# A change to a kernel

A Trainium2 kernel in raw Bass. Each change is traced through the code before it is run; then its result is given, and at the end why.

## The inputs

From the reference program:

~~~python
D_MODEL = 1024
BATCH = 1
SEQ = 512
DEPTH = 2
GRID_W = 64
CTX_LEN = 256
N_EVEN = (DEPTH + 1) // 2
N_ODD = DEPTH // 2
HEAD_DIM = 64
ATTN_HEADS = (D_MODEL // 2) // HEAD_DIM
ATTN_KV_HEADS = ATTN_HEADS // 4
ATTN_GROUP = ATTN_HEADS // ATTN_KV_HEADS
WINDOW = 128
ATTN_BLOCK = 128
ROPE_BASE = 10000.0
HGRN_EXPAND = 128
HGRN_WIDTH = D_MODEL // 2
HGRN_HEADS = HGRN_WIDTH // HGRN_EXPAND
HGRN_DK = HGRN_EXPAND
HGRN_DV = HGRN_EXPAND
CHUNK = 64
RET_HEADS = 4
RET_DK = D_MODEL // RET_HEADS
RET_DV = 2 * RET_DK
RET_BASE = 10000.0
FFN_HIDDEN = -(-8 * D_MODEL // (3 * 256)) * 256
A_Q = ATTN_HEADS * HEAD_DIM
A_KV = ATTN_KV_HEADS * HEAD_DIM
EVEN_PARTS = (('a_q', A_Q), ('a_k', A_KV), ('a_v', A_KV), ('b_q', HGRN_WIDTH), ('b_ff', HGRN_WIDTH),
              ('b_fb', HGRN_WIDTH), ('b_i', HGRN_WIDTH), ('b_g', HGRN_WIDTH))
EVEN_IN = A_Q + 2 * A_KV + 5 * HGRN_WIDTH
EVEN_OUT = A_Q + HGRN_HEADS * HGRN_DV
ODD_OUT = RET_HEADS * RET_DV
EPS = 1e-6
def setup_inputs(seed=0):
    out = dict(first_inputs(seed))
    for name, value in second_inputs(seed + 1).items():
        if name != "x":
            out[name + "_2"] = value
    return out
def setup_inputs(seed=0):
    import zlib
    import numpy as np
    out = dict(_drawn_inputs(seed))
    spreads = {}
    factors = {'norm_g': 3.002,
     'attn_qk_norm_g': 8.0,
     'attn_sink': 8.0,
     'hgrn_out_norm_g': 8.0,
     'hgrn_lb': 8.0,
     'conv_dw_b_2': 11.458,
     'conv_ln_b_2': 20.404,
     'diff_lambda_k2_2': 11.322,
     'post_mix_w_2': 4.056,
     'pre_mlp_w_2': 3.759,
     'post_mlp_w_2': 4.194,
     'conv_ln_w_2': 7.074,
     'diff_lambda_k1_2': 3.797,
     'diff_subln_w_2': 5.852,
     'delta_norm_w_2': 8.0}
    for name, (base, spread) in spreads.items():
        noise = np.random.default_rng([zlib.crc32(name.encode()), seed]).standard_normal(out[name].shape)
        drawn = base * np.exp(spread * noise) if base else spread * noise
        out[name] = jnp.asarray(drawn.astype(out[name].dtype))
    for name, factor in factors.items():
        out[name] = (out[name] * factor).astype(out[name].dtype)
    return out
~~~

## The kernel

This version passes the check below. Parts that the changes do not touch are left out, as marked.

~~~python
from contextlib import ExitStack
import math
import numpy as np
import concourse.bass as bass
from concourse import mybir
ALU = mybir.AluOpType
ACT = mybir.ActivationFunctionType
AXX = mybir.AxisListType.X
F32 = mybir.dt.float32
F32R = mybir.dt.float32r
F16, BF16 = mybir.dt.float16, mybir.dt.bfloat16
U32 = mybir.dt.uint32
P = 128
D = 1024
KD = D // P
CTX, SEQ = 256, 512
T = CTX + SEQ
LAT = slice(CTX, T)
GRID_W = 64
HID = 2816
EVEN_IN = 3328
ODD_DK, ODD_DV, ODD_H = 256, 512, 4
HD = 64
CH = 64
D_FF = 4096
CONV_CH, DIFF_W, DELTA_W = 256, 384, 384
CONV_K = 31
# ... lines 28 to 30 left out
GW = 256
# ... lines 32 to 39 left out
IDENT0, ONES0, BD0 = C0, C0 + P, C0 + 2 * P
# ... lines 41 to 69 left out
def constants():
# ... lines 71 to 108 left out
    at, off = {}, 0
    for n in names:
        c[n] = np.asarray(c[n])
        at[n] = (off, c[n].shape[1])
        off += c[n].shape[1]
    table = np.concatenate([c[n].astype(np.int32).view(np.float32) if n.startswith("tri_") else
# ... lines 115 to 125 left out
    def wait(self, n=None):
# ... lines 127 to 135 left out
class Core:
# ... lines 137 to 148 left out
        self.ps = nc.alloc_psum_tensor("banks", [P, 8, 512], F32)
        self.ring_ready = [nc.alloc_semaphore(f"ring_ready{s}") for s in range(SLOTS)]
        self.ring_count = [0] * SLOTS
        self.table = nc.inline_tensor(table, "tables").ap()
        self.at = at
        self.sets = [[nc.alloc_semaphore(f"stage{r}_{n}") for n in range(SET)] for r in range(3)]
        self.stages = 0
    def sb(self, first, width, rows=P):
        if isinstance(first, int):
            lo, _, part = [p for p in self.parts if p[0] <= first < p[1]][0]
            return part[0:rows, first - lo:first - lo + width]
        return self.parts[2][2][:, bass.ds(first - C0, width)]
# ... lines 161 to 169 left out
    def ident(self):
        return self.sb(IDENT0, P)
# ... lines 172 to 175 left out
    def const(self, name):
        o, w = self.at[name]
        return self.table[:, o:o + w]
    def slot(self, s):
# ... lines 180 to 185 stand in the diff
            last = self.sets[(r + 2) % 3]
            self.nc.sync.sem_clear(range(last[0].num, last[0].num + self.used))
        self.used = n
        self.stages += 1
        return self.sets[r][:n]
# ... lines 191 to 194 left out
class Dense:
    def __init__(self, core, w, rhs, k_tiles, groups, col, segs, finish, split=False, widths=None):
        self.core, self.rhs, self.groups, self.col, self.segs, self.finish = core, rhs, groups, col, segs, finish
# ... lines 198 to 200 left out
        self.chunks = [(c * KD, min(k_tiles, (c + 1) * KD)) for c in range(n)]
        self.body = 4 if n % 2 else 2
# ... lines 203 to 208 stand in the diff
        core, C = self.core, len(self.chunks)
        j, c = divmod(u, C)
# ... lines 211 to 224 left out
    def first_high(self, act, u=0):
# ... lines 226 to 230 left out
    def run(self, name, after=None, before=None, side=None):
        core, nc, C, B, G, K = self.core, self.core.nc, len(self.chunks), self.body, self.groups, self.K
        units, finish = G * C, self.finish
        releases = sum(finish.releases)
        early = before.SEMS if before is not None else 0
        beside = side.SEMS if side is not None else 0
        sems = core.sems(11 + early + finish.SEMS + beside)
# ... lines 238 to 248 left out
        free = [even_free, odd_free]
        fly = self.split and not self.once
        preloaded = self.base is not None
        lo, width = min(s[0] for s in self.segs), sum(s[1] for s in self.segs)
# ... lines 253 to 328 left out
        with nc.Block() as block:
# ... lines 330 to 348 left out
            def _(pe):
# ... lines 350 to 410 left out
                def two_groups():
                    lag = before.LAG
                    for k in range(K + lag):
# ... lines 414 to 416 left out
                        if k == K + lag - 1:
                            before.squares_complete(pe)
# ... lines 419 to 424 stand in the diff
                        two_groups()
                    for j in range(2 if paired else 0, B):
                        group(0, j, True)
                    if side is not None:
                        for i in range(1, G // B):
                            for j in range(B):
                                group(i, j)
                    else:
                        rounds(pe, G // B - 1, lambda i: [group(i + 1, j) for j in range(B)])
                else:
# ... lines 435 to 440 stand in the diff
                    before.gpsimd(pool)
# ... lines 442 to 522 left out
class Finish:
    SEMS = 0
    scalar = vector = None
    after_scalar = False
    releases = (0, 0)
    def takes(self, j):
        return True, True
class ResidualSum(Finish):
    SEMS = 2
    def __init__(self, core, nc, gate, segs, home):
        self.releases = (0, 1)
        lo, w = min(s[0] for s in segs), sum(s[1] for s in segs)
# ... lines 535 to 540 left out
        def vector(dve, g, j, f, banks, free, gates):
            for n, (s, sw) in enumerate(segs):
                x = core.stream((g * 2 + f) * T + s, sw)
                ins = nc.vector.scalar_tensor_tensor(out=x, in0=banks[n], scalar=core.col(gate + (g * 2 + f) * 2 + n),
# ... lines 545 to 561 left out
        self.releases = (0, 1)
# ... lines 563 to 582 left out
        self.releases = (2, 0)
# ... lines 584 to 592 left out
        self.releases = (0, 1)
# ... lines 594 to 600 left out
        self.releases = (0, 1)
# ... lines 602 to 611 left out
class Swiglu(Finish):
    def __init__(self, core, nc, dst, segs):
        self.releases = (1, 0)
        def tile(g, j, f):
            return dst + ((g - j % 2) + f) * T
        def scalar(act, g, j, f, banks, half, free, done):
            for n, (lo, w) in enumerate(segs):
                ins = nc.scalar.activation(core.sb(tile(g, j, f) + lo, w), banks[n], ACT.Silu)
            ins.then_inc(free, 1)
        def vector(dve, g, j, f, banks, free, gates):
            dve.wait_ge(gates, g + f + 2)
            for n, (lo, w) in enumerate(segs):
                o = core.sb(tile(g, j, f) + lo, w)
                ins = nc.vector.tensor_tensor(o, o, banks[n], ALU.mult)
# ... lines 626 to 630 left out
    at = lambda t, r, n, c0=0, cw=P: core.sb(T0 + t * P + c0, cw)[r:r + n]
# ... lines 632 to 661 left out
     mod3_in, rows_summed, rows_copied, mods_turned, bias_added, squared, square_used) = core.sems(18)
# ... lines 663 to 780 left out
class Modulation:
    SEMS = 4
    OPS = 8
    def __init__(self, core, nc, mod_w, first, groups, slots, sums, halves_at):
        self.core, self.nc, self.mod_w, self.first, self.groups = core, nc, mod_w, first, groups
        self.slots, self.sums, self.halves_at = slots, sums, halves_at
        self.before, self.opens = None, False
# ... lines 788 to 797 left out
    def reduced_at(self, j):
        ends = [max(at for at in range(len(self.halves_at)) if 2 * q + 1 in self.halves(at)) + 1
                for q in range(self.groups)]
        return [q for q in range(self.groups) if ends[q] + 1 - ends[q] % 2 == j]
    def load(self, sp, at):
        S = len(self.slots)
# ... lines 804 to 812 left out
    def vector(self, dve, at):
        core, nc = self.core, self.nc
        for m in self.halves(at):
            q, h = divmod(m, 2)
            S = len(self.slots)
# ... lines 818 to 820 left out
            for k in range(4):
                for n in range(2):
                    c = core.col(COND0 + 2 * (4 * h + k) + n)
                    op = self.OPS * m + 2 * k + n
                    if h == 0 and k == 0:
                        ins = nc.vector.tensor_scalar(self.sum(q, n), self.slot(m)[:, k], c, None, ALU.mult)
                    else:
                        dve.wait_ge(self.step, op - 1)
                        ins = nc.vector.scalar_tensor_tensor(out=self.sum(q, n), in0=self.slot(m)[:, k], scalar=c,
                                                             in1=self.sum(q, n), op0=ALU.mult, op1=ALU.add)
                    ins.then_inc(self.step, 1)
    def scalar(self, act, at):
        return
    def column(self, c, n=1):
        return self.core.ps[:, 7, CTX + c:CTX + c + n]
    def tensor(self, pe, j):
# ... lines 837 to 843 stand in the diff
                    mm = nc.tensor.matmul(self.column(q * 8 + 2 * t + n), self.sum(q, n)[:, t * P:(t + 1) * P],
                                          core.sb(ONES0, 1), start=self.opens and q + t + n == 0, stop=True,
# ... lines 846 to 852 stand in the diff
        return
    def finish(self, dve):
        core, nc = self.core, self.nc
        dve.wait_ge(self.reduced, self.groups)
        w = 4 * self.groups
        b = core.sb(PV0 + P + self.first * 4, w).rearrange("p (q n) -> p q n", n=1).broadcast_to([P, w, 2])
# ... lines 859 to 865 stand in the diff
    N, ROWS = 5, 10
    def __init__(self, core, nc, mod):
        self.core, self.nc, self.mod = core, nc, mod
        mod.opens = True
        self.tiles = [core.u(t) for t in range(self.N)]
# ... lines 871 to 876 stand in the diff
        self.vtok = core.u(5)
        self.wmask = core.sb(TW0, 3 * P)
        self.ident16 = core.sb(TW0 + 3 * P, P // 2).bitcast(BF16)
        self.mask16 = core.sb(TW0 + 4 * P, 3 * P // 2).bitcast(BF16)
# ... lines 881 to 887 stand in the diff
        eng.wait_ge(self.free[g % 2], 4 + g // 2 * 4 + 4)
    def load(self, sp, at):
        core = self.core
# ... lines 891 to 898 stand in the diff
            sp.dma_start(self.sin, core.const("sinA")).then_inc(self.tables_in, 16)
            self.swap(sp, 0)
            self.swap(sp, 1)
        if at == 10:
            for m in range(2, self.N):
                sp.wait_ge(self.roped, m - 1)
                self.swap(sp, m)
            sp.wait_ge(self.roped, self.N)
            k = self.tiles[4]
            for half in range(2):
                sp.dma_start(self.kdup[1][half * HD:(half + 1) * HD], k[HD:P]).then_inc(self.kdup_in, 16)
            sp.wait_ge(self.kdup_in, 32)
            sp.dma_start(k[HD:P], k[0:HD]).then_inc(self.kdup_in, 16)
    def swap(self, sp, m):
        x, o, w = self.tiles[m], self.other[m % 2], HD // 2
        for b in range(0, P, HD):
            sp.dma_start(o[b:b + w], x[b + w:b + HD, LAT]).then_inc(self.swapped[m % 2], 16)
            sp.dma_start(o[b + w:b + HD], x[b:b + w, LAT]).then_inc(self.swapped[m % 2], 16)
    def load_last(self, sp, low_done, units):
        sp.wait_ge(low_done, units)
        sp.dma_start(self.wmask, self.core.const("wmask")).then_inc(self.mask_in, 16)
    def scalar(self, act, at):
        core, nc = self.core, self.nc
        for m in self.SQUARES.get(at, ()):
            self.evacuated(act, m // 2)
            if m >= 2:
                act.wait_ge(self.square_used, m - 1)
# ... lines 926 to 931 stand in the diff
        for m in self.COPIES.get(at, ()):
            gain = core.col(PV0 + ROW_QKG + (m == 4))
            act.wait_ge(self.spread, m + 1)
            if m:
                act.wait_ge(self.scaled, m)
            for part, src in ((LAT, core.ps[:, 6, :]), (slice(0, CTX), core.ps[:, 7, 0:CTX])):
                nc.scalar.activation(self.back[:, part], src, ACT.Copy, scale=gain).then_inc(self.copied, 1)
        if at == 10:
            act.wait_ge(self.v_turned, 1)
            nc.scalar.activation(self.vtok[:, 0:SEQ], core.ps[:, 6, :], ACT.Copy)
            nc.scalar.activation(self.vtok[:, SEQ:T], core.ps[:, 7, 0:CTX], ACT.Copy)
# ... lines 943 to 948 stand in the diff
        self.mod.vector(dve, at)
    def sums(self, pe, m):
        core, nc = self.core, self.nc
        pe.wait_ge(self.squared, m + 1)
        place = core.sb(WINDOW0 + 2 * (5 - m), self.ROWS)
        nc.tensor.matmul(core.ps[0:self.ROWS, 6, :], place, self.sq[m % 2][:, LAT], start=(m == 0), stop=(m == self.N - 1))
        nc.tensor.matmul(core.ps[0:self.ROWS, 7, 0:CTX], place, self.sq[m % 2][:, 0:CTX], start=False,
                         stop=(m == self.N - 1), skip_group_check=True).then_inc(self.square_used, 1)
    def spreads(self, pe, m):
        core, nc = self.core, self.nc
        if m == 0:
            pe.wait_ge(self.rstd_done, 1)
# ... lines 961 to 969 stand in the diff
            pe.wait_ge(self.rooted, 2)
        if j == 7:
            pe.wait_ge(self.copied, 4)
        if j == 9:
            pe.wait_ge(self.copied, 2 * self.N)
        self.mod.tensor(pe, j)
        if j in self.SPREADS:
# ... lines 977 to 982 stand in the diff
            self.spreads(pe, self.SPREADS_LATE[j])
        if j == 9:
            pe.wait_ge(self.copied, 2 * self.N)
            for t in range(6):
                mm = nc.tensor.transpose(core.ps[:, 6 + t // 4, (t % 4) * P:(t % 4 + 1) * P],
                                         self.vtok[:, t * P:(t + 1) * P], core.ident())
            mm.then_inc(self.v_turned, 1)
    def gpsimd(self, pool):
        core, nc = self.core, self.nc
        for m, x in enumerate(self.tiles):
            pool.wait_ge(self.copied, 2 * m + 2)
            nc.gpsimd.tensor_tensor(x, x, self.back, ALU.mult).then_inc(self.scaled, 1)
        pool.wait_ge(self.tables_in, 32)
        for m, x in enumerate(self.tiles):
            o = self.other[m % 2]
            pool.wait_ge(self.swapped[m % 2], 64 * (m // 2 + 1))
            nc.gpsimd.tensor_tensor(x[:, LAT], x[:, LAT], self.cos, ALU.mult).then_inc(self.turned, 1)
            nc.gpsimd.tensor_tensor(o, o, self.sin, ALU.mult).then_inc(self.turned, 1)
# ... lines 1001 to 1007 left out
class Home:
    def __init__(self, core, wide):
        self.core, self.wide, self.quarters = core, wide, 6 if wide else 4
# ... lines 1011 to 1019 left out
    def rows(self, n):
        return self.core.sb(ROWS0 + n * P, P, self.quarters)
    def row_sums(self, nc, bank, squares, start=True, stop=True):
# ... lines 1023 to 1027 left out
    def spread(self, nc, n, places):
# ... lines 1029 to 1036 left out
    def table(self, nc):
        nc.scalar.activation(self.core.sb(ROWS0 + 3 * P, 1), self.core.col(ONE), ACT.Sqrt)
class ShiftNorm:
    SEMS = 13
    POOL = (1, 4)
    paired = False
    def __init__(self, core, nc, segs, gain, shift, scale, home, own=False):
        self.core, self.nc, self.segs, self.gain, self.shift, self.scale = core, nc, segs, gain, shift, scale
        self.home, self.own = home, own
        self.lo, self.w = min(s[0] for s in segs), sum(s[1] for s in segs)
# ... lines 1047 to 1054 left out
    def back(self, n):
        return self.core.ps[:, 2 + 4 * n, 0:self.segs[n][1]]
# ... lines 1057 to 1063 left out
    def scalar_first(self, act):
        if self.own:
            for k in range(KD):
                if k >= 4:
                    act.wait_ge(self.square_used, max(1, k - 4))
                self.nc.scalar.activation(self.whole(self.ring[k % 4]), self.whole(self.core.x(k)),
                                          ACT.Square).then_inc(self.squared, 1)
        self.home.table(self.nc)
    def vector_first(self, dve):
        nc, core = self.nc, self.core
# ... lines 1074 to 1077 left out
        if self.own:
            total = self.whole(self.home.total)
            for k in range(1, KD):
                dve.wait_ge(self.squared, k + 1)
                if k > 1:
                    dve.wait_ge(self.square_used, k - 1)
                nc.vector.tensor_tensor(total, total if k > 1 else self.whole(self.ring[0]), self.whole(self.ring[k % 4]),
                                        ALU.add).then_inc(self.square_used, 1)
    def tensor(self, pe):
# ... lines 1087 to 1096 stand in the diff
        self.home.root(nc, 0, 3).then_inc(self.std_done, 1)
        for k in range(KD):
            act.wait_ge(self.scaled, k + 1)
            r = self.ring[k % 4]
            for n, (s, sw) in enumerate(self.segs):
                ins = nc.scalar.activation(core.h(k)[:, s:s + sw], r[:, s:s + sw], ACT.Identity, bias=self.shifts(n, k),
                                           scale=1.0)
            ins.then_inc(self.high, 1)
            if k in self.POOL:
                for n, (s, sw) in enumerate(self.segs):
                    ins = nc.scalar.activation(r[:, s:s + sw], r[:, s:s + sw], ACT.Identity, bias=self.shifts(n, k), scale=1.0)
                ins.then_inc(self.shifted, 1)
    def lower(self, dve, k):
        core = self.core
        dve.wait_ge(self.high, k + 1)
        for n, (s, sw) in enumerate(self.segs):
            ins = self.nc.vector.scalar_tensor_tensor(out=core.h(k, 1)[:, s:s + sw], in0=self.ring[k % 4][:, s:s + sw],
# ... lines 1114 to 1116 left out
    def vector(self, dve):
        core, nc = self.core, self.nc
# ... lines 1119 to 1122 left out
        for k in range(KD):
            if k >= 4:
                self.ready(dve, k - 4)
            for n, (s, sw) in enumerate(self.segs):
                ins = nc.vector.scalar_tensor_tensor(out=self.ring[k % 4][:, s:s + sw], in0=core.x(k)[:, s:s + sw],
# ... lines 1128 to 1138 left out
class PlainNorm:
    SEMS = 16
    POOL = (1, 3, 5)
    LAG = 2
    def __init__(self, core, nc, gain, home, post=None):
        self.core, self.nc, self.gain, self.home, self.post = core, nc, gain, home, post
# ... lines 1145 to 1150 left out
    def keep(self, dve):
        dve.wait_ge(self.spread, 1)
# ... lines 1153 to 1165 left out
    def scalar_first(self, act):
        self.home.table(self.nc)
    def vector_first(self, dve):
        return
# ... lines 1170 to 1179 stand in the diff
    def squares_complete(self, pe):
        pe.wait_ge(self.sq_used, KD)
        self.home.row_sums(self.nc, 7, self.home.total).then_inc(self.summed, 1)
    def back(self, pe):
        pe.wait_ge(self.rstd_done, 1)
        self.home.spread(self.nc, 1, self.places(6)).then_inc(self.spread, 1)
    def scalar(self, act):
        core, nc = self.core, self.nc
# ... lines 1188 to 1206 left out
        core = self.core
# ... lines 1208 to 1224 left out
        core, nc = self.core, self.nc
# ... lines 1226 to 1248 left out
    def gpsimd(self, pool):
        if self.post:
            for k in self.POOL:
                pool.wait_ge(self.scaled, k + 1)
                self.nc.gpsimd.tensor_tensor(self.x(k), self.x(k), self.post[1](k)[:, LAT], ALU.add).then_inc(self.pool_moved, 1)
def final_stage(core, nc, home, w, y, out):
    (summed, std_done, rstd_done, spread, scaled, moved, turned, copied, stored) = core.sems(9)
    tok = core.sb(U0, 4 * D).rearrange("p (t d) -> p t d", t=4)
    with nc.Block() as block:
# ... lines 1258 to 1265 stand in the diff
                    b = (0, 1, 2, 3, 5, 6, 7, 0)[4 * half + t]
                    if half and t == 3:
                        pe.wait_ge(copied, 1)
                    for q in range(4):
                        mm = nc.tensor.transpose(core.ps[:, b, q * P:(q + 1) * P],
                                                 core.x(half * 4 + q)[:, CTX + t * P:CTX + (t + 1) * P], core.ident())
                    mm.then_inc(turned, 1)
        @block.scalar
        def _(act):
            home.table(nc)
            act.wait_ge(summed, 1)
            home.root(nc, 0, 5).then_inc(std_done, 1)
            for n in range(8):
                half, t = divmod(n, 4)
                act.wait_ge(turned, n + 1)
                nc.scalar.activation(tok[:, t, half * 512:half * 512 + 512], core.ps[:, (0, 1, 2, 3, 5, 6, 7, 0)[n], :],
                                     ACT.Copy).then_inc(copied, 1)
# ... lines 1283 to 1299 left out
def group_norm(core, nc, name, groups, ones, count, segs, eps, then=None, scratch=T0):
    lo, w = min(s[0] for s in segs), sum(s[1] for s in segs)
    sq = [core.sb(scratch + b * T, T) for b in range(4)]
    std = [core.sb(scratch + (4 + b) * T, T) for b in range(2)]
    squared, square_used, summed, std_done, rstd_done, scaled, first_high = core.sems(7)
# ... lines 1305 to 1307 left out
    with nc.Block() as block:
# ... lines 1309 to 1349 left out
        def _(dve):
            for g, grp in enumerate(groups):
# ... lines 1352 to 1355 left out
                dve.wait_ge(rstd_done, (g + 1) * ns)
                for src, out, gain, mul in grp:
                    nc.vector.scalar_tensor_tensor(out=out[:, lo:lo + w], in0=src[:, lo:lo + w],
                                                   scalar=core.col(gain), in1=std[g % 2][:, lo:lo + w],
                                                   op0=ALU.mult, op1=ALU.mult).then_inc(scaled, 1)
            if then is not None:
                dve.wait_ge(first_high, 1)
                then.first_low(dve)
        @block.gpsimd
        def _(pool):
            for m, (g, q, (src, out, gain, mul)) in enumerate(items):
                if mul is not None:
                    pool.wait_ge(scaled, m + 1)
                    nc.gpsimd.tensor_tensor(out[:, lo:lo + w], out[:, lo:lo + w], mul[:, lo:lo + w], ALU.mult)
def head_norm(core, nc, name, items, pairs, count, segs, eps, then=None, scratch=T0):
    lo, w = min(s[0] for s in segs), sum(s[1] for s in segs)
    N, R, ns = len(items), 2 if pairs else 1, len(segs)
# ... lines 1373 to 1387 stand in the diff
    with nc.Block() as block:
# ... lines 1389 to 1395 stand in the diff
        def _(act):
            for m, (src, out, gain, mul) in enumerate(items):
                if m >= 4:
# ... lines 1399 to 1404 stand in the diff
            if then is not None:
                then.first_high(act).then_inc(first_high, 1)
        @block.tensor
        def _(pe):
            for m in range(N):
                pe.wait_ge(squared, m + 1)
                for n, (s, sw) in enumerate(segs):
                    mm = nc.tensor.matmul(sums(n), place(m), sq[m % 4][:, s:s + sw], start=(m == 0), stop=(m == N - 1))
                mm.then_inc(square_used, 1)
            for _ in range(4):
                nc.tensor.matmul(core.ps[:, 7, :], core.sb(ONES0, P), core.x(0)[:, LAT], start=True, stop=True)
            pe.wait_ge(rstd_done, ns)
            if pairs:
                pe.wait_ge(table_in, 16)
            for m in range(N):
# ... lines 1420 to 1429 stand in the diff
                nc.vector.reciprocal(r, r).then_inc(rstd_done, 1)
            if then is not None:
                dve.wait_ge(first_high, 1)
                then.first_low(dve)
            for m, (src, out, gain, mul) in enumerate(items):
                dve.wait_ge(spread, m + 1)
                for n, (s, sw) in enumerate(segs):
                    ins = nc.vector.scalar_tensor_tensor(out=out[:, s:s + sw], in0=src[:, s:s + sw], scalar=core.col(gain),
                                                         in1=back(m, n), op0=ALU.mult, op1=ALU.mult)
                ins.then_inc(scaled, 1)
        @block.gpsimd
        def _(pool):
            for m, (src, out, gain, mul) in enumerate(items):
                if mul is not None:
                    pool.wait_ge(scaled, m + 1)
                    nc.gpsimd.tensor_tensor(out[:, lo:lo + w], out[:, lo:lo + w], mul[:, lo:lo + w], ALU.mult)
def window_stage(core, nc, tiles, kdup, vtok, ident16, mask16):
    steps = [(p, i) for p in range(4) for i in range(6)]
    N = len(steps)
# ... lines 1449 to 1482 left out
    with nc.Block() as block:
        @block.tensor
        def _(pe):
            def scores(s):
# ... lines 1487 to 1491 left out
                bank = lambda b, a, w: core.ps[:, (s % 2) * 3 + b, a:a + w]
# ... lines 1493 to 1610 left out
def gla_stage(core, nc, name):
    NCH = T // CH
    orders = [list(range(NCH)), list(range(CTX // CH - 1, -1, -1)) + list(range(NCH - 1, CTX // CH - 1, -1))]
# ... lines 1614 to 1619 left out
    S = core.sb(o, NCH * P); o += NCH * P
# ... lines 1621 to 1634 left out
    turned = flat[:, 0:T]
# ... lines 1636 to 1848 left out
    both = [(0, CTX), (CTX, SEQ)]
# ... lines 1850 to 1853 left out
class OddHeads(Dense):
# ... lines 1855 to 1864 left out
        core, s = self.core, u % SLOTS
        cols = self.col(0, u)
        sp.dma_start(core.slot(s)[:, 0:KD, 0:GW], self.w[:, 0:KD, cols:cols + GW]).then_inc(core.ring_ready[s], 16)
    def run_heads(self, out0, following, before):
        core, nc, N = self.core, self.core.nc, self.UNITS
# ... lines 1870 to 1872 left out
        sems = core.sems(28 + before.SEMS)
# ... lines 1874 to 1880 left out
        bank = lambda u, f, seg: core.ps[:, 4 * seg + (u % 2) * 2 + f, 0:(SEQ, CTX)[seg]]
# ... lines 1882 to 1885 left out
        tail = out0 + 16 * SEQ
# ... lines 1887 to 1899 left out
        sq, total, std = [spare(0), spare(1)], spare(2), spare(3)
# ... lines 1901 to 2183 left out
def odd_mixer(core, nc, a, lat, heads, following, before, home):
    OUT0 = U0 + 12 * T
    view = lambda n: core.sb(OUT0 + n * SEQ - CTX, T)
    m = M0 + 96
# ... lines 2188 to 2193 stand in the diff
def lat_view(core, t):
    return core.sb(U0 + t * SEQ - CTX, T)
IN2_ORDER = (0, 1, 6, 7, 8, 9, 10, 12, 11, 2, 3, 4, 5)
class Convolutions:
    SEMS = 22
    LOADS = 16 * 5
    PAD = CONV_K // 2
# ... lines 2201 to 2204 left out
    def __init__(self, core, nc, l, a, pl):
        self.core, self.nc, self.l, self.a, self.pl = core, nc, l, a, pl
        o = U0 + 26 * SEQ
        self.hb = [core.sb(o + q * 544, SEQ + 2 * self.PAD) for q in range(2)]; o += 2 * 544
        self.tmp = [core.sb(o + n * SEQ, SEQ) for n in range(2)]; o += 2 * SEQ
        self.table = o; o += 6 * P
# ... lines 2211 to 2217 stand in the diff
        self.deep = [(t, q) for t in range(1, CONV_K) for q in range(2)]
        self.deep_at = 0
    def take(self, sems, free):
        (self.table_in, self.pads, self.gated, self.glu, self.deep_first, self.deep_tap, self.short_first, self.short_tap,
         self.silu_done, self.squared, self.square_used, self.rooted, self.inverted, self.spread, self.scaled,
         self.ln_summed, self.centred, self.ln_squared, self.normed, self.gate_pe, self.gate_dve, self.gate_act) = sems
        self.free = free
    def evacuated(self, eng, t):
        at = IN2_ORDER.index(t // 2)
        eng.wait_ge(self.free[at % 2], 2 + at // 2 * 2 + t % 2 + 1)
# ... lines 2228 to 2232 left out
        return self.core.ps[0:12, 5, :]
    def back(self, m):
# ... lines 2235 to 2241 stand in the diff
                sp.dma_start(dst, self.a[n][self.l].rearrange("a b -> (a b)").partition_broadcast(P)).then_inc(self.table_in, 16)
    def scalar(self, act, at):
        core, nc, l = self.core, self.nc, self.l
        if at == 2:
# ... lines 2246 to 2248 left out
            act.wait_ge(self.pads, 1)
            for q in range(2):
                act.wait_ge(self.glu, q + 1)
                nc.scalar.activation(self.cv[q], self.hb[q][:, 0:SEQ], ACT.Identity, bias=core.col(PV0 + ROW_DWB + 2 * l + q),
                                     scale=self.weight(0, q)).then_inc(self.deep_first, 1)
        if at in self.SHORT:
# ... lines 2255 to 2311 left out
        core, nc, pl = self.core, self.nc, self.pl
# ... lines 2313 to 2339 left out
    def vector(self, dve, at):
        core, nc, l = self.core, self.nc, self.l
        self.gate_vector(dve, at)
# ... lines 2343 to 2350 stand in the diff
                dve.wait_ge(self.gated, q + 1)
                nc.vector.tensor_tensor(self.hb[q][:, self.PAD:self.PAD + SEQ], u2(core, q), u2(core, 2 + q),
                                        ALU.mult).then_inc(self.glu, 1)
            dve.wait_ge(self.glu, 2)
            dve.wait_ge(self.pads, 1)
        if at in self.SHORT:
# ... lines 2357 to 2370 left out
        for _ in range(self.DEEP.get(at, 0)):
# ... lines 2372 to 2399 left out
    def tensor(self, pe, j):
        core, nc = self.core, self.nc
# ... lines 2402 to 2422 left out
        if j == 9:
            pe.wait_ge(self.deep_tap, len(self.deep))
            for q in range(2):
                mm = nc.tensor.matmul(core.ps[:, 4, :], core.sb(ONES0, P), self.cv[q], start=(q == 0), stop=(q == 1))
            mm.then_inc(self.ln_summed, 1)
        if j == 11:
            for q in range(2):
                pe.wait_ge(self.ln_squared, q + 1)
                mm = nc.tensor.matmul(core.ps[:, 4, :], core.sb(ONES0, P), self.sq[q], start=(q == 0), stop=(q == 1))
            mm.then_inc(self.ln_summed, 1)
        for m in self.SPREADS.get(j, ()):
            if m == 0:
                pe.wait_ge(self.table_in, self.LOADS)
# ... lines 2436 to 2442 stand in the diff
    def load_last(self, sp, low_done, units):
# ... lines 2444 to 2459 left out
        self.gl, self.nbge, self.sp, self.r = [core.sb(M0 + n * 48, 48) for n in range(4)]
# ... lines 2461 to 2465 left out
        for _ in range(2):
# ... lines 2467 to 2469 left out
        self.at = [take(SEQ), take(SEQ)]
# ... lines 2471 to 2479 left out
        self.both = [u2(core, 2), u2(core, 3)]
# ... lines 2481 to 2483 left out
def turn_stage(core, nc, a, l, pl):
    loads_in, turned = core.sems(2)
    dst = lambda b: (pl.kt if b < 3 else pl.vt).rearrange("p (c n) -> p c n", n=DELTA_W)[:, :, (b % 3) * P:(b % 3 + 1) * P]
    bank = lambda b: core.ps[:, b, :].rearrange("p (c n) -> p c n", n=P)
# ... lines 2488 to 2515 left out
def mixer_stage(core, nc, a, l, pl):
    LV, H, DD = 7, 6, 32
# ... lines 2518 to 2524 left out
     subtracted, turned, turned_copied, weighted, out_done, chain_s) = core.sems(48)
# ... lines 2526 to 2560 left out
    N = len(steps)
# ... lines 2562 to 2568 left out
    with nc.Block() as block:
        @block.tensor
        def _(pe):
# ... lines 2572 to 2723 left out
            for b in range(3):
                for q in range(4):
# ... lines 2726 to 2735 stand in the diff
                    if h < H and lv:
                        turn(h, lv, 0)
                    if h < H:
                        pairs(h, lv)
                    if h < H and lv:
# ... lines 2741 to 2750 stand in the diff
                act.wait_ge(prep_in, 4 * h + d + 1)
                nc.scalar.activation(pl.run[d]["qg"][h % 3][half(h)], prep_bank[half(h)], ACT.Exp).then_inc(row_read, 1)
# ... lines 2753 to 2911 left out
        def _(dve):
# ... lines 2913 to 2957 left out
                nc.vector.tensor_scalar(R["at"][h % 3], R["d"], 0.0, None, ALU.min).then_inc(low_done, 1)
# ... lines 2959 to 3014 left out
            for b in range(3):
                ins = nc.vector.tensor_copy(pl.vt_diff.rearrange("p (q c) -> p q c", c=DIFF_W)[:, :, b * P:(b + 1) * P],
# ... lines 3017 to 3074 left out
def second_layer(core, nc, a, l, lat, plain, into, following, home, before, y):
    view = lambda t: lat_view(core, t)
    y_view = lambda k: core.sb(Y0 - CTX + k * SEQ, T)
    y_at = lambda g, f: Y0 - CTX + g * 2 * SEQ + f * SEQ
# ... lines 3079 to 3085 left out
    head_norm(core, nc, "sub_dn", [(view(4 + t), view(4 + t), SUBG, None) for t in range(3)] +
              [(view(19 + t), view(19 + t), PV0 + ROW_DN + l, view(22 + t)) for t in range(3)],
# ... lines 3088 to 3096 stand in the diff
        following.third = True
    down.run(f"ff2_{l}", after=following)
# ... lines 3099 to 3102 left out
def build(nc, a, y):
    table, at = constants()
    core = Core(nc, table, at)
    ctx_seg, lat_seg = (0, CTX), (CTX, SEQ)
    both, lat = [lat_seg, ctx_seg], [lat_seg]
# ... lines 3108 to 3114 left out
    def ffn1(l, segs, home, up, following):
        m = M0 + 96 * l
        down = Dense(core, a["ffn_w_out"][l], core.u, HID // P, 4, plain(0), segs,
                     ResidualSum(core, nc, m + 5 * 16, segs, home), split=True)
        norm = ShiftNorm(core, nc, segs, PV0 + ROW_NG + l * 16 + 8, m + 3 * 16, m + 4 * 16, home)
        side = None
        if l == 0:
# ... lines 3122 to 3127 stand in the diff
        m = M0 + 96 * l
        return ShiftNorm(core, nc, both, PV0 + ROW_NG + l * 16, m, m + 16, wide, own=False)
    even_in = Dense(core, a["even_w_in"][0], core.h, KD, EVEN_IN // GW, plain(0), both, EvenCopy(core, nc))
    even_in.packed = True
# ... lines 3132 to 3143 stand in the diff
    up = ffn_in(1, lat)
    odd_mixer(core, nc, a, lat, heads, up, mixer_norm(1), narrow)
    into = [second_in(core, nc, a, l, lat, plain) for l in range(2)]
    ffn1(1, lat, narrow, up, into[0])
    before = PlainNorm(core, nc, PV0 + ROW_PREMIX, narrow)
    for l in range(2):
        before = second_layer(core, nc, a, l, lat, plain, into[l], into[1] if l == 0 else None, narrow, before, y)
# ... lines 3151 to 3172 left out
~~~

## The check

Each version is built for the chip and then run in the instruction-level simulator with its race detector on. The run must end, and the outputs must be finite and agree with the reference within bounds. A version can fail by a data race, a semaphore race, a deadlock, NaN or inf, wrong values, a read of memory that it has not written, or a refusal by the build. The simulator fills memory that was never written with NaN and refuses most reads of bytes that still belong to an earlier tile.

## Change 1, to the kernel above

~~~diff
--- before.py
+++ after.py
@@ -180,6 +180,9 @@
         return self.sb(RING0 + s * SLOT_W, SLOT_W).rearrange("p (k n) -> p k n", k=KD)
     def half(self, s, low):
         return self.w_halves[:, (2 * s + low) * SLOT_W:(2 * s + low + 1) * SLOT_W]
+    def hold(self, bank, n):
+        for _ in range(n):
+            self.nc.tensor.matmul(self.ps[0:1, bank, 0:P], self.sb(ONES0, 1), self.ident(), start=True, stop=True)
     def sems(self, n):
         r = self.stages % 3
         if self.stages > 0:
@@ -203,6 +206,7 @@
         self.split, self.once = split, k_tiles <= KD
         self.widths = widths or {}
         self.base, self.retired, self.started, self.third, self.packed = None, False, 0, False, False
+        self.idle = 0
     def width(self, g):
         return self.widths.get(g, GW)
     def load(self, sp, i, u):
@@ -419,6 +423,7 @@
                         if k >= lag:
                             group_tile(1, k - lag)
                     before.back(pe)
+                    core.hold(7, 14)
                 if before is not None:
                     before.tensor(pe)
                     if paired:
@@ -435,6 +440,10 @@
                     rounds(pe, G // B, lambda i: [group(i, j) for j in range(B)])
                 for j in range(G % B):
                     group(G // B, j)
+                if self.idle:
+                    if len(self.segs) > 1:
+                        pe.wait_ge(free[(G - 2) % 2], (G // 2 + G % 2) * 2 * releases)
+                    core.hold(4 + (G - 2) % 2 * 2, self.idle)
             @block.gpsimd
             def _(pool):
                 if before is not None:
@@ -837,7 +846,10 @@
         nc, core = self.nc, self.core
         if j == len(self.halves_at):
             pe.wait_ge(self.step, 2 * self.OPS * self.groups)
-        for q in self.reduced_at(j):
+        for q in self.reduced_at(j)[:1]:
+            self.reduce(pe, q)
+    def reduce(self, pe, q):
+            nc, core = self.nc, self.core
             pe.wait_ge(self.step, 2 * self.OPS * (q + 1))
             for t in range(4):
                 for n in range(2):
@@ -846,7 +858,8 @@
                                           skip_group_check=True)
             mm.then_inc(self.reduced, 1)
     def tensor_late(self, pe, j):
-        return
+        for q in self.reduced_at(j)[1:]:
+            self.reduce(pe, q)
     def load_last(self, sp, low_done, units):
         return
     def gpsimd(self, pool):
@@ -859,7 +872,7 @@
         nc.vector.tensor_tensor(core.sb(M0 + self.first * 8, 2 * w).rearrange("p (q n) -> p q n", n=2),
                                 self.column(0, 2 * w).rearrange("p (q n) -> p q n", n=2), b, ALU.add)
 class QueriesKeys:
-    SEMS = Modulation.SEMS + 16
+    SEMS = Modulation.SEMS + 17
     SQUARES = {1: (0, 1), 2: (2, 3), 3: (4,)}
     SPREADS, SPREADS_LATE = {6: 0, 7: 2, 8: 4}, {6: 1, 7: 3}
     COPIES = {6: (0, 1), 7: (2, 3), 8: (4,)}
@@ -871,6 +884,7 @@
         first, tail = U0 + 24 * T, U0 + 26 * T
         self.sq = [core.sb(first, T), core.sb(first + T, T)]
         self.std, self.table, self.back = core.sb(tail, T, self.ROWS), first + T, core.sb(first, T)
+        self.std_whole = core.sb(tail, T)
         self.cos, self.sin = core.sb(first, SEQ), core.sb(first + SEQ, SEQ)
         self.other = [core.sb(first + 2 * SEQ, SEQ), core.sb(tail, SEQ)]
         self.kdup = [core.u(4), core.sb(tail, T)]
@@ -881,7 +895,8 @@
     def take(self, sems, free):
         self.mod.take(sems[:4], free)
         (self.squared, self.square_used, self.rooted, self.rstd_done, self.table_in, self.spread, self.copied, self.scaled,
-         self.tables_in, self.swapped_even, self.swapped_odd, self.turned, self.roped, self.kdup_in, self.v_turned, self.mask_in) = sems[4:]
+         self.tables_in, self.swapped_even, self.swapped_odd, self.turned, self.roped, self.kdup_in, self.v_turned, self.mask_in,
+         self.std_cleared) = sems[4:]
         self.swapped = [self.swapped_even, self.swapped_odd]
         self.free = free
     def evacuated(self, eng, g):
@@ -891,8 +906,7 @@
         self.mod.load(sp, at)
         if at == 5:
             sp.wait_ge(self.square_used, self.N)
-            sp.dma_start(core.sb(self.table, self.N * P, self.ROWS),
-                         core.const("spread")[0:self.ROWS, 0:self.N * P]).then_inc(self.table_in, 16)
+            sp.dma_start(core.sb(self.table, self.N * P), core.const("spread")[:, 0:self.N * P]).then_inc(self.table_in, 16)
         if at == 9:
             sp.wait_ge(self.scaled, self.N)
             sp.dma_start(self.cos, core.const("cosA")).then_inc(self.tables_in, 16)
@@ -926,6 +940,7 @@
             nc.scalar.activation(self.sq[m % 2], self.tiles[m], ACT.Square).then_inc(self.squared, 1)
         if at == 4:
             act.wait_ge(self.square_used, self.N)
+            act.wait_ge(self.std_cleared, 1)
             for part, src in ((LAT, core.ps[0:self.ROWS, 6, :]), (slice(0, CTX), core.ps[0:self.ROWS, 7, 0:CTX])):
                 nc.scalar.activation(self.std[:, part], src, ACT.Sqrt, bias=core.sb(EPS6, 1, self.ROWS),
                                      scale=1.0 / HD).then_inc(self.rooted, 1)
@@ -943,6 +958,8 @@
         if at == 12:
             act.wait_ge(self.roped, self.N)
     def vector(self, dve, at):
+        if at == 0:
+            self.nc.vector.memset(self.std_whole, 0.0).then_inc(self.std_cleared, 1)
         if at == 4:
             dve.wait_ge(self.rooted, 2)
             self.nc.vector.reciprocal(self.std, self.std).then_inc(self.rstd_done, 1)
@@ -961,9 +978,9 @@
             pe.wait_ge(self.table_in, 16)
         else:
             pe.wait_ge(self.copied, 2 * m)
-        pick = core.sb(self.table + m * P, P, self.ROWS)
-        nc.tensor.matmul(core.ps[:, 6, :], pick, self.std[:, LAT], start=True, stop=True)
-        nc.tensor.matmul(core.ps[:, 7, 0:CTX], pick, self.std[:, 0:CTX], start=True, stop=True,
+        pick = core.sb(self.table + m * P, P)
+        nc.tensor.matmul(core.ps[:, 6, :], pick, self.std_whole[:, LAT], start=True, stop=True)
+        nc.tensor.matmul(core.ps[:, 7, 0:CTX], pick, self.std_whole[:, 0:CTX], start=True, stop=True,
                          skip_group_check=True).then_inc(self.spread, 1)
     def tensor(self, pe, j):
         if j == 5:
@@ -977,6 +994,9 @@
             self.spreads(pe, self.SPREADS[j])
     def tensor_late(self, pe, j):
         core, nc = self.core, self.nc
+        if j in self.SPREADS_LATE:
+            pe.wait_ge(self.copied, 2 * self.SPREADS_LATE[j])
+        self.mod.tensor_late(pe, j)
         for m in self.SQUARES.get(j, ()):
             self.sums(pe, m)
         if j in self.SPREADS_LATE:
@@ -1087,10 +1107,12 @@
         if self.own:
             pe.wait_ge(self.square_used, KD - 1)
         self.home.row_sums(self.nc, 3, self.home.total).then_inc(self.summed, 1)
+        self.core.hold(7, 6)
         pe.wait_ge(self.rstd_done, 1)
         places = [self.back(n)[:, t:t + P] for t0 in range(0, self.w, P) for n, (s, sw) in enumerate(self.segs)
                   for t in (self.lo + t0 - s,) if 0 <= t < sw]
         self.home.spread(self.nc, 0, places).then_inc(self.spread, 1)
+        self.core.hold(7, 13)
     def scalar(self, act):
         core, nc = self.core, self.nc
         act.wait_ge(self.summed, 1)
@@ -1170,10 +1192,13 @@
     def tensor(self, pe):
         if self.post:
             self.home.row_sums(self.nc, 5, self.home.total).then_inc(self.y_summed, 1)
+            self.core.hold(7, 6)
             pe.wait_ge(self.y_rstd, 1)
             self.home.spread(self.nc, 0, self.places(4)).then_inc(self.y_spread, 1)
+            self.core.hold(7, 16)
         else:
             self.home.row_sums(self.nc, 7, self.home.total).then_inc(self.summed, 1)
+            self.core.hold(5, 4)
     def after_tile(self, pe, g, k):
         if not self.post and (g, k) == (0, 4):
             self.back(pe)
@@ -1258,8 +1283,10 @@
         @block.tensor
         def _(pe):
             home.row_sums(nc, 5, home.total).then_inc(summed, 1)
+            core.hold(7, 6)
             pe.wait_ge(rstd_done, 1)
             home.spread(nc, 0, [core.ps[:, 4, q * P:(q + 1) * P] for q in range(4)]).then_inc(spread, 1)
+            core.hold(7, 20)
             for half in range(2):
                 pe.wait_ge(moved, 4 * half + 4)
                 for t in range(4):
@@ -1373,15 +1400,15 @@
     rows = R * N
     sq = [core.sb(scratch + b * T, T) for b in range(4)]
     std, table = core.sb(scratch + 4 * T, T), scratch + 5 * T
-    squared, square_used, std_done, rstd_done, table_in, spread, scaled, first_high = core.sems(8)
+    squared, square_used, std_cleared, std_done, rstd_done, table_in, spread, scaled, first_high = core.sems(9)
     turns = 6 // ns
     sums = lambda n: core.ps[0:rows, n, 0:segs[n][1]]
     back = lambda m, n: core.ps[:, 2 + (m % turns) * ns + n, 0:segs[n][1]]
     eps_col = core.sb(eps, 1, rows)
     def pick(m):
         if pairs:
-            return core.sb(table + m * P, P, rows)
-        return core.sb(IDENT0 + m, 1, rows).broadcast_to([rows, P])
+            return core.sb(table + m * P, P)
+        return core.sb(IDENT0 + m, 1).broadcast_to([P, P])
     def place(m):
         first = WINDOW0 + (0 if pairs else 22) + R * (5 - m)
         return core.sb(first, rows)
@@ -1389,7 +1416,7 @@
         @block.sync
         def _(sp):
             if pairs:
-                sp.dma_start(core.sb(table, N * P, rows), core.const("spread")[0:rows, 0:N * P]).then_inc(table_in, 16)
+                sp.dma_start(core.sb(table, N * P), core.const("spread")[:, 0:N * P]).then_inc(table_in, 16)
             if then is not None:
                 then.preload(sp)
         @block.scalar
@@ -1399,6 +1426,7 @@
                     act.wait_ge(square_used, m - 3)
                 nc.scalar.activation(sq[m % 4][:, lo:lo + w], src[:, lo:lo + w], ACT.Square).then_inc(squared, 1)
             act.wait_ge(square_used, N)
+            act.wait_ge(std_cleared, 1)
             for n, (s, sw) in enumerate(segs):
                 nc.scalar.activation(std[0:rows, s:s + sw], sums(n), ACT.Sqrt, bias=eps_col,
                                      scale=1.0 / count).then_inc(std_done, 1)
@@ -1420,10 +1448,11 @@
                 if m >= turns:
                     pe.wait_ge(scaled, m - turns + 1)
                 for n, (s, sw) in enumerate(segs):
-                    mm = nc.tensor.matmul(back(m, n), pick(m), std[0:rows, s:s + sw], start=True, stop=True)
+                    mm = nc.tensor.matmul(back(m, n), pick(m), std[:, s:s + sw], start=True, stop=True)
                 mm.then_inc(spread, 1)
         @block.vector
         def _(dve):
+            nc.vector.memset(std[:, lo:lo + w], 0.0).then_inc(std_cleared, 1)
             for n, (s, sw) in enumerate(segs):
                 dve.wait_ge(std_done, n + 1)
                 r = std[0:rows, s:s + sw]
@@ -2188,6 +2217,7 @@
     out = Dense(core, a["odd_w_out"][0], view, ODD_H * ODD_DV // P, 4, lambda ib, j: ib * GW + j * GW, lat,
                 ResidualSum(core, nc, m + 2 * 16, lat, home), split=True)
     heads.run_heads(OUT0, out, before)
+    out.idle = 11
     out.run("odd_out", after=following)
 def u2(core, t):
     return core.sb(U0 + t * SEQ, SEQ)
@@ -2211,7 +2241,7 @@
         assert o <= Y0
         o = Y0 + SEQ
         self.sq = [core.sb(o + n * SEQ, SEQ) for n in range(4)]; o += 4 * SEQ
-        self.std = core.sb(o, SEQ, 12); o += SEQ
+        self.std, self.std_whole = core.sb(o, SEQ, 12), core.sb(o, SEQ); o += SEQ
         self.ln_root = core.sb(o, SEQ); o += SEQ
         assert o <= ROWS0
         self.cv = [u2(core, 2 + q) for q in range(2)]
@@ -2235,7 +2265,7 @@
         return self.core.ps[:, (6, 7, 5)[m % 3], :]
     def load(self, sp, at):
         if at == 0:
-            sp.dma_start(self.core.sb(self.table, 6 * P, 12), self.core.const("spread")[0:12, :]).then_inc(self.table_in, 16)
+            sp.dma_start(self.core.sb(self.table, 6 * P), self.core.const("spread")).then_inc(self.table_in, 16)
             for d, n in enumerate(("fw", "bw")):
                 sp.dma_start(self.pl.cum[d], self.core.const("cum_" + n)).then_inc(self.table_in, 16)
             for dst, n in ((self.pl.dtb, "delta_dt_bias_2"), (self.pl.al, "delta_A_log_2")):
@@ -2343,8 +2373,8 @@
         if at == 0:
             for q in range(2):
                 nc.vector.memset(self.hb[q][:, 0:self.PAD], 0.0)
-                ins = nc.vector.memset(self.hb[q][:, self.PAD + SEQ:], 0.0)
-            ins.then_inc(self.pads, 1)
+                nc.vector.memset(self.hb[q][:, self.PAD + SEQ:], 0.0)
+            nc.vector.memset(self.std_whole, 0.0).then_inc(self.pads, 1)
         if at == 2:
             for q in range(2):
                 self.evacuated(dve, q)
@@ -2436,7 +2466,7 @@
                 pe.wait_ge(self.inverted, 1)
             if m >= 3:
                 pe.wait_ge(self.scaled, m - 2)
-            nc.tensor.matmul(self.back(m), core.sb(self.table + m * P, P, 12), self.std, start=True,
+            nc.tensor.matmul(self.back(m), core.sb(self.table + m * P, P), self.std_whole, start=True,
                              stop=True).then_inc(self.spread, 1)
     def tensor_late(self, pe, j):
         return
@@ -2726,10 +2756,13 @@
                     mm = nc.tensor.transpose(core.ps[:, 5 + b, cc(q)], u2(core, 10 + b)[:, cc(q)], core.ident())
             mm.then_inc(v_turned, 1)
             prepare(0, 0)
+            core.hold(1, 6)
             pe.wait_ge(v_copied, 1)
             scores(0)
+            core.hold(1, 5)
             for step in range(1, 4):
                 prepare(0, step)
+                core.hold(1, 8)
             for h in range(H + 1):
                 for lv in range(LV):
                     t = level_of(h, lv)
@@ -2741,10 +2774,14 @@
                         turn(h, lv, 1)
                     before(h, lv)
                     attend(t, 0)
+                    if h == H:
+                        core.hold(1, 3)
                     if h < H and lv:
                         products(h, lv)
                     behind(h, lv)
                     attend(t, 1)
+                    if h == H:
+                        core.hold(1, 3)
         @block.scalar
         def _(act):
             def row_exp(h, d):
@@ -3088,9 +3125,11 @@
               True, HD, lat, EPSD, then=out)
     up = Dense(core, a["w_ff1_2"][l], core.h, KD, D_FF // GW, plain(0), lat, ScaledSquaredRelu(core, nc, U0))
     up.third = True
+    out.idle = 9
     out.run(f"out2_{l}", after=up)
     down = Dense(core, a["w_ff2_2"][l], view, D_FF // P, 4, plain(0), lat,
                  CopySum(core, nc, y_at, home), split=True)
+    up.idle, down.idle = 14, 9
     up.run(f"ff1_{l}", after=down, before=PlainNorm(core, nc, PV0 + ROW_PREMLP + 8 * l, home,
                                                     (PV0 + ROW_POSTMIX + 8 * l, y_view)))
     if following is not None:
@@ -3122,6 +3161,7 @@
             side = Modulation(core, nc, a["mod_w"], 12, 12, (U0 + 22 * T,), (U0 + 22 * T + 2048, U0 + 22 * T + 3072),
                               [1, 1, 1, 2, 1] * 4)
             side.before = norm
+        up.idle, down.idle = 14, 16 if l == 0 else 11
         up.run(f"up{l}", after=down, before=norm, side=side)
         down.run(f"down{l}", after=following)
     def mixer_norm(l):
@@ -3132,12 +3172,14 @@
     opening_stage(core, nc, a, a["x"][0], a["ctx"][0], wide, even_in)
     slots, sums = (U0 + 16 * T, U0 + 16 * T + 2048), (U0 + 16 * T + 4096, U0 + 16 * T + 5120)
     qk = QueriesKeys(core, nc, Modulation(core, nc, a["mod_w"], 4, 8, slots, sums, [2] * 8))
+    even_in.idle = 7
     even_in.run("even_in", before=mixer_norm(0), side=qk)
     cat = (0, 1, 2, 3, 18, 19, 20, 21)
     even_out = Dense(core, a["even_w_out"][0], lambda k: core.u(cat[k]), KD, 4, plain(0), both,
                      ResidualSum(core, nc, M0 + 2 * 16, both, wide), split=True)
     even_mixer(core, nc, a, qk, even_out)
     up = ffn_in(0, both)
+    even_out.idle = 16
     even_out.run("even_out", after=up)
     heads = OddHeads(core, a["odd_w_in"][0], both)
     ffn1(0, both, wide, up, heads)
~~~

### Trace

1. The hunks in order.
- `Core.hold(bank, n)`: n matmuls into partition 0, columns 0:128 of a bank.
- `Dense.idle`: new attribute.
- `two_groups`: `core.hold(7, 14)` after `before.back(pe)`.
- End of the PE program in `Dense.run`: a conditional wait on `free`, then `core.hold(4 + (G - 2) % 2 * 2, self.idle)`.
- `Modulation`: `reduce` split out; later q values go to `tensor_late`.
- `QueriesKeys`: one more semaphore, `std_whole`, 128-row spread matmuls, a memset, a wait on `copied`.
- `ShiftNorm`, `PlainNorm`, `final_stage`: holds on banks 7 and 5.
- `head_norm`: 128-row picks, `std_cleared`.
- `Convolutions`: `std_whole`, 128-row table.
- `mixer_stage`: holds on bank 1.
- `idle` values: odd_out 11, out2 9, ff1 14, ff2 9, up 14, down 16 or 11, even_in 7, even_out 16.

2. `hold` as an operand. `self.sb(ONES0, 1)` is a 128 by 1 stationary, `self.ident()` is 128 by 128, and the output is 1 by 128 fp32 in one bank. This is legal. It writes PSUM, so no other engine may be in that bank and quadrant meanwhile. The Trainium skill's PSUM page says that two engines in one bank and quadrant collide even at disjoint columns. The question for each call is who last read that bank.

3. `ShiftNorm.tensor`: `hold(7, 6)` follows `row_sums` in bank 3 and precedes the groups. `back(n)` is bank 2 or 6. No printed reader of bank 7 is active there, and the second hold, 13 long, precedes the first group too. Its bits are set on columns 0:128. `Modulation.column` sits at `CTX + c`, 256 and up, so the values there are not touched. Closed for the printed readers.

4. `PlainNorm`: `row_sums` goes to bank 7 and ACT takes the root from it. `back` waits `rstd_done`, which follows the root, so `hold(7, 14)` comes after that read. In the `post` branch sums go to bank 5 and the spread to bank 4, and the hold is on 7, which no printed line reads yet. In the other branch `hold(5, 4)` avoids bank 7 while ACT reads it. `final_stage` sums in 5, spreads in 4, holds in 7; bank 7 first receives a transpose later on the same PE queue.

5. `QueriesKeys` sums. `SEMS` is 4 + 17; the unpacking of `sems[4:]` now has 17 names (the old 16 and `std_cleared`). The memset of `std_whole` at step 0 precedes the ACT `Sqrt` through `act.wait_ge(self.std_cleared, 1)`. The ten rows are then overwritten, and the other 118 remain 0. The table DMA now fills all 128 partitions with `const("spread")[:, ...]`, so no NaN row enters the contraction. `square_used` at N precedes that DMA over `sq[1]`. These accesses are ordered.

6. `Modulation.reduce`. With `[2] * 8` and 8 groups, `halves_at` has 8 entries and each q ends at one step; `reduced_at` rounds up to even j, giving two q values for j = 2, 4, 6, 8. The first runs in `tensor`, the second in `tensor_late`; each increments `reduced` once, total 8, which `finish` waits for. Could a late reduce meet a bank 7 read by ACT? For j = 6 the added `pe.wait_ge(self.copied, 2 * self.SPREADS_LATE[j])` asks 2, and copy 0's two increments supply it. For j = 8 `spreads(pe, 4)` has run in `tensor`, ACT may then read bank 7 for m = 4, and 8 is not in `SPREADS_LATE`. Here q = 7 would be reduced into bank 7 in `tensor_late`. Does `reduced_at(8)` hold two values? `ends` for q = 6 and 7 depends on `halves`, which is left out, so this stays open.

7. `head_norm`: nine names and `sems(9)`. The memset of `std[:, lo:lo + w]` is before the ACT root by `std_cleared`. `pick` in the non-pair case is one identity column over 128 rows, so only row m contributes. `Convolutions`: `std_whole` is cleared before `pads`, and `scalar` at step 2 waits `pads`; the table has all rows. VectorE runs a FIFO, with each increment on its engine instruction. Settled.

8. The end hold with two segments. The new wait is `free[(G - 2) % 2]` at `(G // 2 + G % 2) * 2 * releases`. What does `free` count? `QueriesKeys.evacuated` waits `4 + g // 2 * 4 + 4` for group g of `even_in`. Group 0 done is therefore 8 and group 2 done is 12: four per group, on top of a starting 4. `Convolutions.evacuated` waits `2 + at // 2 * 2 + t % 2 + 1`: two per group, starting 2. In both, the start equals one whole group, `2 * releases`, on either parity. The lines that add the start are left out, but both printed consumers depend on it.

9. `even_in`: G = 3328 / 256 = 13, parity 1. Odd groups 1, 3, 5, 7, 9, 11 are six, giving 4 + 24 = 28. The wait is (6 + 1) * 4 = 28, so group 11 is covered and the wait is reachable. Bank 6 was last read by ACT at step 10, before ACT's later evacuation on its FIFO queue. No deadlock here.

10. `up` of layer 0: `HID` is 2816, so gate and up give 22 groups of 256; `Swiglu.releases` is `(1, 0)`, sum 1. Parity is 0 and the hold is on bank 4. Even groups 0 to 20 are eleven; with the start the full count is 2 + 22 = 24. The wait is (11 + 0) * 2 = 22, which is reached once group 18 is released. Group 20, the last even one, is not covered. Is bank 4 one of its banks? `OddHeads.bank` is `4 * seg + (u % 2) * 2 + f`, and the hold formula picks the second segment's bank for the same parity. For group 20, f = 0, that is bank 4, read by `nc.scalar.activation(core.sb(...), banks[n], ACT.Silu)` before its `then_inc(free, 1)`.

11. Does something else order that read before the hold? PE issues group 20, then group 21, whose banks are freed by group 19, then waits for 22 and holds. `Modulation` waits on `step`, which tracks modulation products and not this evacuation. No printed line closes it.

12. `even_out` runs before it: G = 4, `ResidualSum.releases` `(0, 1)`, both segments, idle 16. Even groups 0 and 2; full count 2 + 4 = 6. The wait is 2 * 2 = 4, met by group 0. Group 2's VectorE read of bank 4 through `in0=banks[n]` is unordered against the hold. `down` of layer 0 has the same numbers. For odd G the formula is complete and for even G one group short.

13. Single-segment runs (`odd_out`, out2, ff1, ff2, layer 1) skip the wait; bank 4 or above is then outside their first-segment banks, and the earlier norm's reads precede the hold. In `mixer_stage` bank 1's readers are left out.

14. Ranking. The shortfall in step 12 is met first, at the end of `even_out`, and recurs in `up` and `down`. It rests on the starting offset holding for every `Dense`, which both printed `evacuated` functions support. Without an offset the `even_in` wait would instead be unreachable, so the formula cannot suit both parities under one convention. The forecast is a PSUM race between the hold and the evacuation of group G - 2.

Verdict before the run: it fails with a data race (chance of passing: 23 in 100).

### Result

The version failed with a data race.

~~~text
PsumBankConflict: PSUM bank conflict (core 0): PE WRITE(banks) and the earlier DVE READ(banks) both use PSUM bank 4, partitions 0-31, and nothing orders them: the earlier instruction is DVE instruction #589 and engine PE is only synchronized with DVE instructions through #587.
Prior Instruction I-5713 : DVE TensorScalarPtr out=[dt.float32@stream_49_set+3072:[[6144, 128], [1, 256]]] in=[dt.float32@banks_set+2048:[[4096, 128], [1, 256]], dt.float32@kept_51_set+1065:[[22480, 128], [1, 1]], dt.float32@stream_49_set+3072:[[6144, 128], [1, 256]]] op0=AluOpType.mult reverse0=False op1=AluOpType.add reverse1=False apply_transpose=False is_tensor_scalar_addr=False is_scalar_tensor_tensor=True is_tensor_tensor_scan=False negate_second_output=False  update:S[stage2_3]++1
Current Instruction I-5600 :  PE Matmult wait:S[stage2_3]>=4 out=[dt.float32@banks_set+2048:[[4096, 1], [1, 128]]] in=[dt.float32@kept_51_set:[[22480, 128], [1, 128]], dt.float32@kept_51_set+128:[[22480, 128], [1, 1]]] start_tensor_calc=True stop_tensor_calc=True tile_size=(128, 32) tile_position=(0, 0) 
~~~

## Trying a fix

Step 12 found this: DVE #589, ResidualSum's bank 4 read, increments stage2_3, and the PE hold's stage2_3>=4 misses it. PE's order stops at #587. The run is likely even_out. Complete counts need G // 2 + 1 groups, the initial one included; this also repairs up and down.

~~~diff
--- before.py
+++ after.py
@@ -443,5 +443,5 @@
                 if self.idle:
                     if len(self.segs) > 1:
-                        pe.wait_ge(free[(G - 2) % 2], (G // 2 + G % 2) * 2 * releases)
+                        pe.wait_ge(free[(G - 2) % 2], (G // 2 + 1) * 2 * releases)
                     core.hold(4 + (G - 2) % 2 * 2, self.idle)
             @block.gpsimd
~~~

The wait becomes 6 for G = 4 and 24 for layer 0's up, and stays 28 for even_in, so group G - 2 is fully evacuated before the hold. Both totals are reachable if the initial group of releases exists everywhere. The left-out start values, and holds in later stages such as bank 1 of mixer_stage that this failure may have hidden, are the remaining risks. Chance of passing: 70 in 100.

The patched version passed the check.

The pass confirms that 6 and 24 are reachable and leave no conflict that the check reports; the patched version was not run on a chip. The patch cures the fault. It waits for all of group G - 2, which is slightly more than bank 4 needs: in `even_out` the bank 4 read is the f = 0 one, whose release is the fifth count, and the sixth belongs to f = 1. It keeps every hold, but for even `G` gives up the hold's overlap with the evacuation of group G - 2. Naming `even_out` and relying on the initial group everywhere rested on left-out lines. The printed code shows no other place to mend.

## Why change 1 failed

The deciding rule is that a TensorE write must be ordered after the earlier reads of the same bank and quadrant by another engine, and a release count proves this only if it includes that reader's release, a later release by the same engine, or a release issued behind a wait that covers that reader. `free` starts one group ahead, so the last group of a parity needs one group's increments more than the groups of that parity.

Before the change these lines had no such write: after the last group's matmuls PE wrote nothing more in `Dense.run`, so its final evacuations needed no wait from PE.

A chip is exposed too: the PSUM page of the Trainium skill says that a TensorE write and a VectorE read in one bank and quadrant raise `PSUM_COLLISION`. The hold also overwrites partition 0, columns 0:128, which that read covers. How often they overlap was not run.

The trace in hindsight. The forecast was right. Step 12 decided it, using step 8's start count. The full count of 6 is not printed in the message, but it is what the patched version asks.

Step 6 is false where it says "rounds up to even j, giving two q values for j = 2, 4, 6, 8". `ends[q] + 1 - ends[q] % 2` is always odd, so `reduced_at(6)` and `reduced_at(8)` are empty. The doubt about a late reduce at j = 8 falls by that line, whatever `halves` holds.

Step 8 inferred the start from two consumers because the adding lines are left out; the results support it. The same shortfall in `up`, steps 10 and 11, was not reached if the failing run is `even_out`; the patched version asks 24 there. Step 13 leaves bank 1 of `mixer_stage` open because its readers are left out; the patched version passed with those holds in place.

To carry over. When an added TensorE write waits on a release count, compute the count for the last group that used that bank, including any starting credit, for both even and odd group totals.
